# A change to a kernel

A Trainium2 kernel in raw Bass. Each change is traced through the code before it is run; then its result is given, and at the end why.

## The inputs

From the reference program:

~~~python
D_MODEL = 2048
BATCH = 1
SEQ = 256
DEPTH = 2
N_A_LAYERS = max(1, DEPTH // 2)
N_B_LAYERS = DEPTH - N_A_LAYERS
D_SGU = D_MODEL
SGU_CHUNK = 128
SGU_GROUPS = 16
SGU_GROUP_DIM = D_SGU // SGU_GROUPS
HEAD_DIM = 128
N_HEADS = D_MODEL // HEAD_DIM
MOBA_BLOCK = 256
MOBA_TOPK = 3
Q_CHUNK = 8
D_FF = -(-8 * D_MODEL // (3 * 256)) * 256
EPS = 1e-6
kernel_name = "yoco_sgu_moba_hybrid"
_drawn_inputs = setup_inputs
def setup_inputs(seed: int = 0) -> dict:
    key = jax.random.key(seed)
    ks = iter(jax.random.split(key, 32))
    f32 = jnp.float32
    nrm = lambda shape, scale: jax.random.normal(next(ks), shape, f32) * scale
    gain = lambda shape: 1.0 + 0.02 * jax.random.normal(next(ks), shape, f32)
    return {
        "x": jax.random.normal(next(ks), (BATCH, SEQ, D_MODEL), f32),
        "a_norm": gain((N_A_LAYERS, D_MODEL)),
        "a_w_in": nrm((N_A_LAYERS, D_MODEL, 2 * D_SGU), D_MODEL ** -0.5),
        "a_ln_g": gain((N_A_LAYERS, D_SGU)),
        "a_ln_b": nrm((N_A_LAYERS, D_SGU), 0.02),
        "a_w_s": nrm((N_A_LAYERS, SGU_GROUPS, SGU_CHUNK, SGU_CHUNK), SGU_CHUNK ** -0.5),
        "a_b_s": gain((N_A_LAYERS, SGU_GROUPS, SGU_CHUNK)),
        "a_w_out": nrm((N_A_LAYERS, D_SGU, D_MODEL), D_SGU ** -0.5),
        "kv_norm": gain((D_MODEL,)),
        "w_k": nrm((D_MODEL, D_MODEL), D_MODEL ** -0.5),
        "w_v": nrm((D_MODEL, D_MODEL), D_MODEL ** -0.5),
        "k_norm": gain((HEAD_DIM,)),
        "b_norm": gain((N_B_LAYERS, D_MODEL)),
        "b_w_q": nrm((N_B_LAYERS, D_MODEL, D_MODEL), D_MODEL ** -0.5),
        "b_q_norm": gain((N_B_LAYERS, HEAD_DIM)),
        "b_w_o": nrm((N_B_LAYERS, D_MODEL, D_MODEL), D_MODEL ** -0.5),
        "ffn_norm": gain((DEPTH, D_MODEL)),
        "ffn_w_gate": nrm((DEPTH, D_MODEL, D_FF), D_MODEL ** -0.5),
        "ffn_w_up": nrm((DEPTH, D_MODEL, D_FF), D_MODEL ** -0.5),
        "ffn_w_down": nrm((DEPTH, D_FF, D_MODEL), D_FF ** -0.5),
    }
def setup_inputs(seed=0):
    import zlib
    import numpy as np
    out = dict(_drawn_inputs(seed))
    spreads = {}
    factors = {'a_norm': 3.049,
     'a_ln_g': 7.11,
     'a_ln_b': 6.998,
     'a_b_s': 4.636,
     'kv_norm': 8.0,
     'k_norm': 8.0,
     'b_norm': 8.0,
     'b_q_norm': 8.0,
     'ffn_norm': 3.37}
    for name, (base, spread) in spreads.items():
        noise = np.random.default_rng([zlib.crc32(name.encode()), seed]).standard_normal(out[name].shape)
        drawn = base * np.exp(spread * noise) if base else spread * noise
        out[name] = __import__('jax').numpy.asarray(drawn.astype(out[name].dtype))
    for name, factor in factors.items():
        out[name] = (out[name] * factor).astype(out[name].dtype)
    return out
~~~

## The kernel

This version passes the check below. Parts that the changes do not touch are left out, as marked.

~~~python
from contextlib import ExitStack
import concourse.bass as bass
from concourse import mybir
F32 = mybir.dt.float32
F32R = mybir.dt.float32r
ACT = mybir.ActivationFunctionType
ALU = mybir.AluOpType
AX_X = mybir.AxisListType.X
P = 128
CH = 512
HG = 2
RAW = 4
RING = 4
EPS = 1e-6
NEG = -1e30
class Tally:
# ... lines 17 to 24 left out
    def wait(self):
        count = self.base + self.n
        self.engine.wait_ge(self.sem, count if self.i is None else self.i * self.per + count)
    def enter(self, i, per, first=0):
# ... lines 29 to 33 left out
def yoco_kernel(nc, x, a_norm, a_w_in, a_ln_g, a_ln_b, a_w_s, a_b_s, a_w_out, kv_norm, w_k, w_v, k_norm,
                b_norm, b_w_q, b_q_norm, b_w_o, ffn_norm, ffn_w_gate, ffn_w_up, ffn_w_down, out):
    _, S, D = x.shape
    F = ffn_w_gate.shape[2]
    G = a_w_s.shape[1]
    TT = S // P
    KB = D // P
    FB = F // P
    NC = D // CH
    NF = F // CH
    HPC = CH // P
# ... lines 45 to 48 left out
    hg_before, slot_before = {}, {}
    hg, slots = 0, [0] * RAW
    for name, units, kb in PHASES:
        hg_before[name], slot_before[name] = hg, list(slots)
        hg += units * kb // HG
        per_body = (1 if kb == KB else 2) * kb // (2 * HG)
        for g in range(units * kb // (2 * HG)):
# ... lines 56 to 61 stand in the diff
    w_gate_k = [ffn_w_gate[n, :, :].rearrange("(k p) n -> p k n", p=P) for n in range(2)]
    w_up_k = [ffn_w_up[n, :, :].rearrange("(k p) n -> p k n", p=P) for n in range(2)]
    w_down_k = [ffn_w_down[n, :, :].rearrange("(k p) n -> p k n", p=P) for n in range(2)]
    w_v_k = w_v.rearrange("(k p) n -> p k n", p=P)
    w_k_k = w_k.rearrange("(k p) n -> p k n", p=P)
    w_q_k = b_w_q[0, :, :].rearrange("(k p) n -> p k n", p=P)
    w_o_k = b_w_o[0, :, :].rearrange("(k p) n -> p k n", p=P)
    x_tiles = x[0, :, :].rearrange("(t p) n -> p t n", p=P)
    out_tiles = out[0, :, :].rearrange("(t p) n -> p t n", p=P)
    with ExitStack() as ctx:
# ... lines 72 to 76 left out
        w_hi = sb("w_hi", [P, RING, HG, CH], F32R)
        w_lo = sb("w_lo", [P, RING, HG, CH], F32R)
        a_hi = sb("a_hi", [P, KB, S], F32R)
        a_lo = sb("a_lo", [P, KB, S], F32R)
        res = sb("res", [P, TT, D], F32)
        stage = sb("stage", [P, TT, CH], F32)
        ident = sb("ident", [P, P], F32)
        junk_b = sb("junk_b", [P, CH], mybir.dt.bfloat16)
        gains = sb("gains", [P, 6 * KB], F32)
# ... lines 86 to 97 left out
        A_NORM, KV_NORM, B_NORM, FFN0, FFN1, B_S = (n * KB for n in range(6))
        with ExitStack() as part:
# ... lines 100 to 102 left out
            ln_gain = sb("ln_gain", [P, D], F32, part)
            ln_bias = sb("ln_bias", [P, D], F32, part)
            w_sT = sb("w_sT", [P, G, P], F32, part)
            u_nat = sb("u_nat", [P, TT, CH], F32, part)
        with ExitStack() as part:
            w_s_nat = sb("w_s_nat", [P, G, P], F32, part)
            junk_a = sb("junk_a", [P, D], F32, part)
            rows = sb("rows", [6 * KB, P], F32, part)
# ... lines 111 to 113 left out
        with ExitStack() as part:
            o_hi = sb("o_hi", [P, KB, S], F32R, part)
            o_lo = sb("o_lo", [P, KB, S], F32R, part)
# ... lines 117 to 119 left out
            kT = sb("kT", [P, HPC, S], F32, part)
            qT = sb("qT", [P, HPC, S], F32, part)
            sq_nat = sb("sq_nat", [P, TT, HPC, P], F32, part)
            mask = sb("mask", [P, 3, P], F32, part)
            score = sb("score", [P, 3, P], F32, part)
            prob = sb("prob", [P, 3, P], F32, part)
# ... lines 126 to 131 stand in the diff
        w_used = sem("w_used")
        staged = sem("staged")
        transposed = sem("transposed")
        lhs_hi = sem("lhs_hi")
        lhs_lo = sem("lhs_lo")
        res_saved = sem("res_saved")
        x_landed = [sem(f"x_landed{c}") for c in range(NC)]
        rows_landed, ws_landed, ln_landed = sem("rows_landed"), sem("ws_landed"), sem("ln_landed")
        hgain_landed = sem("hgain_landed")
        ident_ready, mask_ready, ws_masked = sem("ident_ready"), sem("mask_ready"), sem("ws_masked")
        rows_transposed, gains_ready = sem("rows_transposed"), sem("gains_ready")
# ... lines 143 to 152 left out
        scored, maxed, exped = sem("scored"), sem("maxed"), sem("exped")
        probT_done, probT_ready, pv_done, head_out = sem("probT_done"), sem("probT_ready"), sem("pv_done"), sem("head_out")
# ... lines 155 to 157 left out
        @block.sync
        def _(sp):
            def load(slot, src, prev_hg):
# ... lines 161 to 175 stand in the diff
                load_unit(w_in_u, i * CH, i * 8 + hg_before["u"])
            with sp.Fori(0, NC) as i:
                load_unit(w_out_k, i * CH, i * 8 + hg_before["wout"])
            def gate_up(layer):
                base = hg_before[f"gu{layer}"]
# ... lines 181 to 183 left out
            def down(layer):
                base = hg_before[f"down{layer}"]
                per = FB // 4
                for c0 in range(0, NC, 2):
                    for g in range(2 * per):
                        hg0 = base + c0 * FB // HG + 2 * g
                        back = 2 if g < 2 and c0 else 6
# ... lines 191 to 195 left out
            base = hg_before["qkv"]
            load_unit(w_v_k, 0, base, after_down=True)
            load_unit(w_k_k, 0, base + 8)
            load_unit(w_q_k, 0, base + 16)
            with sp.Fori(1, NC) as i:
# ... lines 201 to 207 stand in the diff
            for c in range(NC):
                sp.wait_ge(staged, batches["out"] + c + 1 - NC)
                sp.dma_start(out_tiles[:, :, c * CH:(c + 1) * CH], res[:, :, c * CH:(c + 1) * CH])\
                    .then_inc(stored, 16)
            sp.wait_ge(stored, 16 * NC)
        @block.gpsimd
        def _(pool):
# ... lines 215 to 220 left out
            pool.wait_ge(ws_landed, 16)
            nc.gpsimd.affine_select(out=w_s_nat[:, :, :], in_=w_s_nat[:, :, :], compare_op=ALU.is_ge, fill=0.0,
                                    base=0, pattern=[[0, G], [-1, P]], channel_multiplier=1).then_inc(ws_masked, 1)
            def inverse_root(dst, src, scale, eps, done):
                step.inc(nc.gpsimd.tensor_scalar(dst, src, scale, eps, ALU.mult, ALU.add))
                step.wait()
                nc.gpsimd.tensor_tensor(dst, dst, power[:, 0:dst.shape[1]], ALU.pow).then_inc(done, 1)
# ... lines 228 to 240 left out
            def head_norms(i):
                for n, (scale, eps) in enumerate(((1.0 / P, EPS), (1.0, EPS * P))):
                    pool.wait_ge(kq_ss, i * 2 + (n + 1))
                    src = head_ss[:, n, :, :].rearrange("p t h -> p (t h)")
                    dst = head_rs[:, n, :, :].rearrange("p t h -> p (t h)")
# ... lines 246 to 250 left out
        def _(act):
            step = Tally(act, act_step)
            slot_n = list(slot_before["v"])
            def split(m, j, slot_count=None, gain=None):
# ... lines 255 to 257 left out
                if not (isinstance(m, int) and m < RING):
                    act.wait_ge(w_used, m - (RING - 1))
                src = raw[:, raw_slot, (j % 2) * HG:(j % 2 + 1) * HG, :]
                dst = w_hi[:, j % RING, :, :]
                if gain is None:
                    nc.scalar.activation(dst, src, ACT.Copy).then_inc(hi_split, 1)
                    return
                for k in range(HG):
                    kb = HG * (j % (KB // HG)) + k
# ... lines 267 to 269 left out
            def unit(m0, counts, hooks, j0=0, n=KB // HG, gain=None):
                for j in range(n):
                    split(m0 + j, j0 + j, counts[j // 2], gain)
                    for work in hooks.get(j, ()):
                        work()
            def landed(units, i=None, per=1, n=0):
                return [((slot_n[s] + n + 1) * 16) if i is None else i * (16 * per) + (slot_n[s] + n + 1) * 16
                        for s in range(RAW)]
# ... lines 278 to 293 stand in the diff
                act.wait_ge(staged, b + 1 - NC)
                nc.scalar.activation(res[:, :, c * CH:(c + 1) * CH], stage[:, :, :], ACT.Copy)
                step.inc(nc.scalar.activation(junk_b[:, :], stage[:, 0, :], ACT.Square,
                                              accum_out=sums[:, n, 0, c:c + 1]))
# ... lines 298 to 316 stand in the diff
                for t in range(TT):
                    ins = nc.scalar.activation(v_nat[:, t, c * CH:(c + 1) * CH], acc[c % 2][t][:, :],
# ... lines 319 to 324 stand in the diff
                    ins = nc.scalar.activation(junk_a[:, :], res[:, t, :], ACT.Square,
                                               accum_out=sums[:, 0, t, 0:1])
                    if t < TT - 1:
# ... lines 328 to 335 stand in the diff
                for n, bank in enumerate((tr[0], tr[1], acc[2][0], acc[2][1])):
                    ins = nc.scalar.activation(w_sT[:, 4 * n:4 * n + 4, :].rearrange("p g s -> p (g s)"),
                                               bank[:, :], ACT.Copy)
                ins.then_inc(wsT_ready, 1)
            def read_u(c):
                act.wait_ge(w_used, hg_before["u"] + 8 * (c + 1))
                if c:
                    act.wait_ge(staged, c)
# ... lines 344 to 359 left out
            def gate_up(layer, norm, last_save, last_lhs):
                base, b0 = hg_before[f"gu{layer}"], batches[f"h{layer}"]
                def read_gate(i):
                    act.wait_ge(w_used, i * 16 + (base + 8))
# ... lines 364 to 407 left out
            def read_val(i):
                act.wait_ge(w_used, i * 24 + (base + 8))
# ... lines 410 to 414 left out
            def read_kq(i, n):
                act.wait_ge(w_used, i * 24 + (base + 16 + 8 * n))
                dst = (k_nat, q_nat)[n]
                for t in range(TT):
                    ins = nc.scalar.activation(dst[:, t, :, :].rearrange("p h d -> p (h d)"), acc[1 + n][t][:, :],
                                               ACT.Copy, scale=rstd[:, 2, t:t + 1])
                ins.then_inc(kq_raw, 1)
                act.wait_ge(kq_raw, i * 2 + (n + 1))
                if n == 0:
                    if not isinstance(i, int):
                        act.wait_ge(kq_ss, i * 2)
                else:
                    act.wait_ge(kq_ss, i * 2 + 1)
                nc.scalar.activation(sq_nat[:, :, :, :].rearrange("p t h d -> p (t h d)"),
                                     dst[:, :, :, :].rearrange("p t h d -> p (t h d)"), ACT.Square)\
                    .then_inc(kq_squared, 1)
            def take_kqT(i, n):
                act.wait_ge(kq_transposed, i * 2 + (n + 1))
                dst = (kT, qT)[n]
                for j in range(2):
                    ins = nc.scalar.activation(dst[:, 2 * j:2 * j + 2, :].rearrange("p h s -> p (h s)"),
                                               tr[j][:, :], ACT.Copy, scale=head_gain[:, n:n + 1])
                ins.then_inc(kq_ready, 1)
            def exps(i, h):
                act.wait_ge(maxed, i * HPC + (h + 1))
                for t, (a, b) in enumerate(((0, 1), (1, 3))):
                    ins = nc.scalar.activation(prob[:, a:b, :].rearrange("p n s -> p (n s)"),
                                               score[:, a:b, :].rearrange("p n s -> p (n s)"), ACT.Exp,
                                               bias=neg_max[:, t:t + 1], accum_out=row_sum[:, t:t + 1])
                ins.then_inc(exped, 1)
            def take_probT(i, h):
                act.wait_ge(probT_done, i * HPC + (h + 1))
                nc.scalar.activation(probT[:, :, :].rearrange("p n s -> p (n s)"), tr[1][:, 0:3 * P], ACT.Copy)\
                    .then_inc(probT_ready, 1)
            def o_hi_part(i):
                lhs_hi_part(i + batches["o"], o_hi, i * HPC)
# ... lines 451 to 457 left out
            def qkv_body(i, first):
                ii = None if first else i
                hooks = {} if first else attention_hooks(i - 1)
                hooks[3] = [lambda: save_chunk(2, NC - 1, batches["x2"] + NC - 1)] if first else [lambda: read_kq(i - 1, 1)]
                if first:
# ... lines 463 to 469 stand in the diff
            qkv_body(0, True)
# ... lines 471 to 490 stand in the diff
            down(1)
        @block.vector
        def _(dve):
            step = Tally(dve, dve_step)
            def split(m, j, gain=None):
                dve.wait_ge(hi_split, m + 1)
                src = raw[:, j // 2 % RAW, (j % 2) * HG:(j % 2 + 1) * HG, :]
                hi, lo = w_hi[:, j % RING, :, :].bitcast(F32), w_lo[:, j % RING, :, :]
                if gain is None:
                    nc.vector.tensor_tensor(lo, src, hi, ALU.subtract).then_inc(lo_split, 1)
                    return
                for k in range(HG):
                    kb = HG * (j % (KB // HG)) + k
                    ins = nc.vector.scalar_tensor_tensor(
                        out=lo[:, k, :], in0=src[:, k, :], scalar=gains[:, gain + kb:gain + kb + 1],
                        in1=hi[:, k, :], op0=ALU.mult, op1=ALU.subtract)
                ins.then_inc(lo_split, 1)
            def unit(m0, hooks, j0=0, n=KB // HG, gain=None):
                for j in range(n):
# ... lines 510 to 527 stand in the diff
            def add_residual(phase, n_hg, c, b, saved, in_place=False):
                dve.wait_ge(w_used, hg_before[phase] + n_hg * (c + 1))
                if not in_place:
                    dve.wait_ge(transposed, b)
                    if saved:
                        dve.wait_ge(res_saved, saved)
                for t in range(TT):
                    old = res[:, t, c * CH:(c + 1) * CH]
                    ins = nc.vector.tensor_tensor(old if in_place else stage[:, t, :], acc[c % 2][t][:, :], old,
                                                  ALU.add)
                ins.then_inc(staged, 1)
            def total_squares(n, saved):
# ... lines 540 to 547 stand in the diff
            def v_stats(c):
                dve.wait_ge(v_ready, c + 1)
                for t in range(TT):
                    step.inc(nc.vector.bn_stats(ln_stats[:, t, c, :], v_nat[:, t, c * CH:(c + 1) * CH]))
                if c == NC - 1:
                    step.wait()
                    for t in range(TT):
                        ins = nc.vector.bn_aggr(ln_mv[:, t, :], ln_stats[:, t, :, :].rearrange("p c s -> p (c s)"))
                    ins.then_inc(mv_ready, 1)
            def layer_norm(c):
                dve.wait_ge(ln_rstd_ready, 1)
                dve.wait_ge(ln_landed, 32)
# ... lines 560 to 570 left out
            def gate(c):
# ... lines 572 to 574 left out
                for t in range(TT):
                    for g in range(HPC):
                        cols = slice(g * P, (g + 1) * P)
                        col = B_S + HPC * c + g
                        ins = nc.vector.scalar_tensor_tensor(
# ... lines 580 to 587 stand in the diff
                else:
                    hooks = {5: [lambda c=c: layer_norm(c)],
                             7: [lambda c=c: gate(c - 1),
                                 lambda c=c: lhs_lo_part(batches["gated"] + c - 1, g_hi, g_lo, HPC * (c - 1))]}
                unit(hg_before["u"] + 8 * c, hooks)
# ... lines 593 to 600 left out
            def gate_up(layer, norm, first_hooks):
                base, b0 = hg_before[f"gu{layer}"], batches[f"h{layer}"]
                def hidden(i, u_end):
                    dve.wait_ge(w_used, u_end)
# ... lines 605 to 609 left out
                    ins.then_inc(staged, 1)
# ... lines 611 to 641 left out
            def square_sums(i, n):
                dve.wait_ge(kq_squared, i * 2 + (n + 1))
                nc.vector.tensor_reduce(head_ss[:, n, :, :], sq_nat[:, :, :, :], AX_X, ALU.add).then_inc(kq_ss, 1)
            def norm_heads(i, n):
                dve.wait_ge(kq_rs, i * 2 + (n + 1))
                nat = (k_nat, q_nat)[n][:, :, :, :].rearrange("p t h d -> p (t h) d")
                rs = head_rs[:, n, :, :].rearrange("p t (h a) -> p (t h) a", a=1).to_broadcast([P, TT * HPC, P])
                nc.vector.tensor_tensor(nat, nat, rs, ALU.mult).then_inc(kq_normed, 1)
            def maxima(i, h):
                dve.wait_ge(scored, i * HPC + (h + 1))
                step.inc(nc.vector.tensor_tensor(score[:, :, :].rearrange("p n s -> p (n s)"), tr[0][:, 0:3 * P],
                                                 mask[:, :, :].rearrange("p n s -> p (n s)"), ALU.add))
                step.wait()
                for t, (a, b) in enumerate(((0, 1), (1, 3))):
                    ins = nc.vector.tensor_reduce(neg_max[:, t:t + 1], score[:, a:b, :].rearrange("p n s -> p (n s)"),
                                                  AX_X, ALU.max, negate=True)
                ins.then_inc(maxed, 1)
            def head_output(i, h):
                dve.wait_ge(exped, i * HPC + (h + 1))
                step.inc(nc.vector.reciprocal(row_inv[:, :], row_sum[:, :]))
                step.wait()
                dve.wait_ge(pv_done, i * HPC + (h + 1))
                if h == 0:
# ... lines 665 to 671 stand in the diff
                lhs_lo_part(i + batches["o"], o_hi, o_lo, i * HPC)
            def attention_hooks(i):
                hooks = {4: [lambda: square_sums(i, 1)], 6: [lambda: norm_heads(i, 1)], 11: [lambda: maxima(i, 0)]}
                for h in range(HPC):
                    hooks[14 + 3 * h] = [lambda h=h: head_output(i, h)]
# ... lines 677 to 680 left out
            def qkv_body(i, first):
# ... lines 682 to 689 left out
                for n, gain in enumerate((KV_NORM, KV_NORM, B_NORM)):
                    unit(i * 24 + (base + 8 * n),
                         {j - 8 * n: f for j, f in hooks.items() if 8 * n <= j < 8 * n + 8}, gain=gain)
            qkv_body(0, True)
            dve.wait_ge(mask_ready, 2)
            with dve.Fori(1, NC) as i:
# ... lines 696 to 715 stand in the diff
                    lambda: lhs_lo_part(batches["x3"] + NC - 1, a_hi, a_lo, HPC * (NC - 1), FFN1)]})
            down(1, hidden)
# ... lines 718 to 769 stand in the diff
            ins.then_inc(wsT_done, 1)
            def mix(c):
                pe.wait_ge(ln_done, c + 1)
                if c == 0:
                    pe.wait_ge(wsT_ready, 1)
                pe.wait_ge(lhs_lo, batches["gated"] + c)
# ... lines 776 to 789 left out
            last = batches["gated"] + NC - 1
# ... lines 791 to 794 left out
            with pe.Fori(1, NC // 2) as i:
                for s in range(2):
                    pe.wait_ge(staged, i * 2 + (batches["x1"] - NC + s - 1))
                    unit(i * 16 + (hg_before["wout"] + 8 * s), g_hi, g_lo, s,
                         {3: [lambda s=s: transpose_batch(i * 2 + (batches["x1"] + s - 1))]})
            def gate_up(layer):
                base, b0 = hg_before[f"gu{layer}"], batches[f"h{layer}"]
                with pe.Fori(0, NF) as i:
                    pe.wait_ge(staged, i + (b0 - 1 - NC))
                    unit(i * 16 + base, a_hi, a_lo, 0, {3: [lambda: transpose_batch(i + (b0 - 1))]}, {0: b0 - 1, 6: b0})
                    pe.wait_ge(staged, i + (b0 - NC))
                    unit(i * 16 + (base + 8), a_hi, a_lo, 1)
                    pe.wait_ge(silu_ready, i + (NF * layer + 1))
            def down(layer):
# ... lines 809 to 811 left out
                pe.wait_ge(staged, b0 - NC)
                unit(base + n, h_hi, h_lo, 1, {3: [lambda: transpose_batch(b0)]} if layer == 0 else {}, j0=n, n=n)
                with pe.Fori(1, NC // 2) as i:
                    for s in range(2):
                        pe.wait_ge(staged, i * 2 + (b0 - NC + s - 1))
                        unit(i * 2 * n + (base + n * s), h_hi, h_lo, s,
                             {3: [lambda s=s: transpose_batch(i * 2 + (b0 + s - 1))]} if layer == 0 else {},
                             j0=n * s, n=n)
            gate_up(0)
            down(0)
            def transpose_heads(i, n):
                pe.wait_ge(kq_normed, i * 2 + (n + 1))
                if n == 0:
                    pe.wait_ge(lhs_lo, i + batches["o"])
                else:
                    pe.wait_ge(kq_ready, i * 2 + 1)
                nat = (k_nat, q_nat)[n]
                for h in range(HPC):
                    for t in range(TT):
                        at = h % 2 * S + t * P
                        ins = nc.tensor.transpose(tr[h // 2][:, at:at + P], nat[:, t, h, :], ident[:, :])
                ins.then_inc(kq_transposed, 1)
            def scores(i, h):
# ... lines 835 to 846 stand in the diff
            def values(i, h):
                pe.wait_ge(probT_ready, i * HPC + (h + 1))
# ... lines 849 to 865 stand in the diff
                for n in range(3):
                    if not isinstance(i, int):
                        if n == 0:
# ... lines 869 to 871 left out
                    elif n < 2:
                        pe.wait_ge(staged, batches["x2"] + 3 + n - NC)
                    unit(i * 24 + (base + 8 * n), a_hi, a_lo, n,
                         {j - 8 * n: f for j, f in hooks.items() if 8 * n <= j < 8 * n + 8}, lhs_waits if n == 0 else {})
            b_last = batches["x2"] + NC - 1
# ... lines 877 to 901 stand in the diff
        "b_norm", "b_w_q", "b_q_norm", "b_w_o", "ffn_norm", "ffn_w_gate", "ffn_w_up", "ffn_w_down"]
def kernel(**inputs):
    import numpy as _np
# ... lines 905 to 909 left out
    for name in _INS:
        a = _np.ascontiguousarray(inputs[name])
        arrays[f"in_{name}_dram"] = a
        args.append(nc.dram_tensor(f"in_{name}_dram", a.shape, _mybir.dt.from_np(a.dtype), kind="ExternalInput").ap())
    shape = tuple(inputs["x"].shape)
    args.append(nc.dram_tensor("out_0_dram", shape, _mybir.dt.float32, kind="ExternalOutput").ap())
# ... lines 916 to 918 left out
~~~

## The check

Each version is built for the chip and then run in the instruction-level simulator with its race detector on. The run must end, and the outputs must be finite and agree with the reference within bounds. A version can fail by a data race, a semaphore race, a deadlock, NaN or inf, wrong values, a read of memory that it has not written, or a refusal by the build. The simulator fills memory that was never written with NaN and refuses most reads of bytes that still belong to an earlier tile. The race detector takes semaphore waits and drains, with what follows from them, as order. Queue order serves between TensorE's matmuls and transposes, except in the row-tile case below; on another engine it does not order a compute instruction's write after an earlier compute instruction's read, whatever the distance. It also counts as data races, when nothing orders them, two engines on one PSUM bank and 32-partition quadrant, reads included; two matmuls from different row tiles of one tiling mode into one bank and quadrant; and two Pool instructions in which different Q7 cores both read or both write the same 16 partitions, the cores being counted from each operand's start partition. A wait on an engine's compute instruction covers its earlier compute instructions. Most reads of SBUF or PSUM bytes last written under another tensor's name are refused, padding included.

## Change 1, to the kernel above

~~~diff
--- before.py
+++ after.py
@@ -56,6 +56,7 @@
             slots[g % per_body % RAW] += 1
     batches = {"x": 0, "gated": NC, "x1": 2 * NC, "h0": 3 * NC, "x2": 3 * NC + NF, "o": 4 * NC + NF,
                "x3": 5 * NC + NF, "h1": 6 * NC + NF, "out": 6 * NC + 2 * NF}
+    WO_FIRST = [(0, 0), (0, 1), (0, 2), (1, 0), (1, 1), (1, 2), (0, 3), (1, 3)]
     w_in_v = a_w_in[0, :, D:2 * D].rearrange("(k p) n -> p k n", p=P)
     w_in_u = a_w_in[0, :, 0:D].rearrange("(k p) n -> p k n", p=P)
     w_out_k = a_w_out[0, :, :].rearrange("(k p) n -> p k n", p=P)
@@ -126,6 +127,7 @@
             probT = sb("probT", [P, 3, P], F32, part)
         acc = [[ctx.enter_context(nc.psum_tensor(f"acc{s}_{t}", [P, CH], F32)) for t in range(TT)] for s in range(3)]
         tr = [ctx.enter_context(nc.psum_tensor(f"tr{j}", [P, CH], F32)) for j in range(2)]
+        x_banks = [tr, acc[2], acc[1], tr]
         raw_landed = [sem(f"raw_landed{s}") for s in range(RAW)]
         hi_split = sem("hi_split")
         lo_split = sem("lo_split")
@@ -161,15 +163,20 @@
                 if prev_hg is not None:
                     sp.wait_ge(lo_split, prev_hg)
                 sp.dma_start(raw[:, slot, :, :], src).then_inc(raw_landed[slot], 16)
-            def load_unit(w, col, hg0, first=False, after_down=False):
+            def load_unit(w, col, hg0, after_down=False):
                 for j in range(KB // 4):
-                    back = None if first else (2 if after_down and j < 2 else 6)
-                    load(j, w[:, 4 * j:4 * j + 4, bass.ds(col, CH)],
-                         None if back is None else hg0 + 2 * j - back)
-            for c in range(NC):
+                    back = 2 if after_down and j < 2 else 6
+                    load(j, w[:, 4 * j:4 * j + 4, bass.ds(col, CH)], hg0 + 2 * j - back)
+            for n, v in enumerate((a_norm[0, :], kv_norm, b_norm[0, :], ffn_norm[0, :], ffn_norm[1, :])):
+                sp.dma_start(rows[n * KB:(n + 1) * KB, :], v.rearrange("(k p) -> k p", p=P)).then_inc(rows_landed, 16)
+            sp.dma_start(rows[5 * KB:6 * KB, :], a_b_s[0, :, :]).then_inc(rows_landed, 16)
+            def load_x(c):
                 sp.dma_start(res[:, :, c * CH:(c + 1) * CH], x_tiles[:, :, c * CH:(c + 1) * CH])\
                     .then_inc(x_landed[c], 16)
-            load_unit(w_in_v, 0, 0, first=True)
+            for j, chunks in enumerate(((0,), (1, 2), (3,), ())):
+                for c in chunks:
+                    load_x(c)
+                load(j, w_in_v[:, 4 * j:4 * j + 4, 0:CH], None)
             with sp.Fori(1, NC) as i:
                 load_unit(w_in_v, i * CH, i * 8)
             with sp.Fori(0, NC) as i:
@@ -201,7 +208,9 @@
                 load_unit(w_v_k, i * CH, i * 24 + base)
                 load_unit(w_k_k, i * CH, i * 24 + (base + 8))
                 load_unit(w_q_k, i * CH, i * 24 + (base + 16))
-            with sp.Fori(0, NC) as i:
+            for n, (c, g) in enumerate(WO_FIRST):
+                load(n % RAW, w_o_k[:, 4 * g:4 * g + 4, c * CH:(c + 1) * CH], hg_before["wo"] + 2 * n - 6)
+            with sp.Fori(2, NC) as i:
                 load_unit(w_o_k, i * CH, i * 8 + hg_before["wo"])
             gate_up(1)
             down(1)
@@ -278,16 +287,16 @@
             def advance(units):
                 for s in range(RAW):
                     slot_n[s] += units
-            def lhs_hi_part(b, hi, kb, gain=None):
+            def lhs_hi_part(b, hi, kb, gain=None, banks=tr):
                 act.wait_ge(transposed, b + 1)
                 for j in range(2):
                     if gain is None:
                         dst = hi[:, bass.ds(kb + 2 * j, 2), :].rearrange("p k s -> p (k s)")
-                        ins = nc.scalar.activation(dst, tr[j][:, :], ACT.Copy)
+                        ins = nc.scalar.activation(dst, banks[j][:, :], ACT.Copy)
                     else:
                         for k in range(2):
                             kk = kb + 2 * j + k
-                            ins = nc.scalar.activation(hi[:, kk, :], tr[j][:, k * S:(k + 1) * S], ACT.Copy,
+                            ins = nc.scalar.activation(hi[:, kk, :], banks[j][:, k * S:(k + 1) * S], ACT.Copy,
                                                        scale=gains[:, gain + kk:gain + kk + 1])
                 ins.then_inc(lhs_hi, 1)
             def save_chunk(n, c, b):
@@ -298,19 +307,13 @@
                 step.wait()
                 nc.scalar.activation(junk_b[:, :], stage[:, 1, :], ACT.Square,
                                      accum_out=sums[:, n, 1, c:c + 1]).then_inc(res_saved, 1)
-            for n, v in enumerate((a_norm[0, :], kv_norm, b_norm[0, :], ffn_norm[0, :], ffn_norm[1, :])):
-                act.dma_start(rows[n * KB:(n + 1) * KB, :], v.rearrange("(k p) -> k p", p=P)).then_inc(rows_landed, 16)
-            act.dma_start(rows[5 * KB:6 * KB, :], a_b_s[0, :, :]).then_inc(rows_landed, 16)
-            act.dma_start(w_s_nat[:, :, :], a_w_s[0, :, :, :].rearrange("g t s -> t g s")).then_inc(ws_landed, 16)
-            act.dma_start(ln_gain[:, :], a_ln_g[0, :].partition_broadcast(P)).then_inc(ln_landed, 16)
-            act.dma_start(ln_bias[:, :], a_ln_b[0, :].partition_broadcast(P)).then_inc(ln_landed, 16)
             act.dma_start(head_gain[:, 0:1], k_norm.rearrange("(p a) -> p a", a=1)).then_inc(hgain_landed, 16)
             act.dma_start(head_gain[:, 1:2], b_q_norm[0, :].rearrange("(p a) -> p a", a=1)).then_inc(hgain_landed, 16)
             act.wait_ge(rows_transposed, 1)
-            nc.scalar.activation(gains[:, :], acc[2][0][:, 0:6 * KB], ACT.Copy).then_inc(gains_ready, 1)
+            nc.scalar.activation(gains[:, :], acc[0][0][:, 0:6 * KB], ACT.Copy).then_inc(gains_ready, 1)
             act.wait_ge(gains_ready, 1)
-            for c in range(NC):
-                lhs_hi_part(c, a_hi, HPC * c, A_NORM)
+            def x_hi_part(c):
+                lhs_hi_part(c, a_hi, HPC * c, A_NORM, x_banks[c])
             def read_v(c):
                 act.wait_ge(w_used, hg_before["v"] + 8 * (c + 1))
                 act.wait_ge(rstd_ready, 1)
@@ -319,6 +322,9 @@
                                                ACT.Gelu_apprx_tanh, scale=rstd[:, 0, t:t + 1])
                 ins.then_inc(v_ready, 1)
             def x_squares():
+                act.dma_start(w_s_nat[:, :, :], a_w_s[0, :, :, :].rearrange("g t s -> t g s")).then_inc(ws_landed, 16)
+                act.dma_start(ln_gain[:, :], a_ln_g[0, :].partition_broadcast(P)).then_inc(ln_landed, 16)
+                act.dma_start(ln_bias[:, :], a_ln_b[0, :].partition_broadcast(P)).then_inc(ln_landed, 16)
                 for t in range(TT):
                     for c in range(NC):
                         act.wait_ge(x_landed[c], 16)
@@ -328,8 +334,11 @@
                         step.inc(ins)
                         step.wait()
                 ins.then_inc(sums_ready, 1)
+            x_hi_part(0)
             for c in range(NC):
-                unit(hg_before["v"] + 8 * c, landed(NC, n=c), {3: [lambda c=c: read_v(c - 1) if c else x_squares()]})
+                hooks = {3: [lambda c=c: read_v(c - 1)]} if c else {
+                    0: [lambda: x_hi_part(1)], 1: [lambda: x_hi_part(2)], 2: [lambda: x_hi_part(3)], 3: [x_squares]}
+                unit(hg_before["v"] + 8 * c, landed(NC, n=c), hooks)
             advance(NC)
             def take_wsT():
                 act.wait_ge(wsT_done, 1)
@@ -463,7 +472,7 @@
                     hooks[7] = [lambda: lhs_hi_part(batches["x2"] + NC - 1, a_hi, HPC * (NC - 1))]
                     act.wait_ge(hgain_landed, 32)
                 hooks[11] = [lambda: read_val(i)] + hooks.get(11, [])
-                hooks[19] = [lambda: read_kq(i, 0)] + hooks.get(19, [])
+                hooks[19] = hooks.get(19, []) + [lambda: read_kq(i, 0)]
                 for n, gain in enumerate((KV_NORM, KV_NORM, B_NORM)):
                     unit(i * 24 + (base + 8 * n), landed(0, ii, 3, n),
                          {j - 8 * n: f for j, f in hooks.items() if 8 * n <= j < 8 * n + 8}, gain=gain)
@@ -471,20 +480,19 @@
             with act.Fori(1, NC) as i:
                 qkv_body(i, False)
             advance(3 * NC)
-            for c in range(NC):
-                if c == 0:
-                    def last_attention():
-                        read_kq(NC - 1, 1)
-                        for n in range(2):
-                            take_kqT(NC - 1, n)
-                        for h in range(HPC):
-                            exps(NC - 1, h)
-                            take_probT(NC - 1, h)
-                    hooks = {3: [last_attention, lambda: o_hi_part(NC - 1)]}
-                else:
-                    hooks = {3: [lambda c=c: save_chunk(3, c - 1, batches["x3"] + c - 1)],
-                             7: [lambda c=c: lhs_hi_part(batches["x3"] + c - 1, a_hi, HPC * (c - 1), FFN1)]}
-                unit(hg_before["wo"] + 8 * c, landed(NC, n=c), hooks)
+            g = NC - 1
+            hooks = {3: [lambda: read_kq(g, 1)], 4: [lambda: take_kqT(g, 0)], 6: [lambda: take_kqT(g, 1)]}
+            for h in range(HPC):
+                hooks[7 + 2 * h] = [lambda h=h: exps(g, h)]
+                hooks[8 + 2 * h] = [lambda h=h: take_probT(g, h)]
+            hooks[15] = [lambda: o_hi_part(g)]
+            unit(hg_before["wo"], [16 * (slot_n[n % RAW] + n // RAW + 1) for n in range(len(WO_FIRST))], hooks, n=16)
+            def x3(c):
+                return [lambda: save_chunk(3, c, batches["x3"] + c)]
+            def x3_hi(c):
+                return [lambda: lhs_hi_part(batches["x3"] + c, a_hi, HPC * c, FFN1)]
+            unit(hg_before["wo"] + 16, landed(NC, n=2), {3: x3(0), 7: x3_hi(0) + x3(1)})
+            unit(hg_before["wo"] + 24, landed(NC, n=3), {3: x3_hi(1) + x3(2), 7: x3_hi(2)})
             advance(NC)
             gate_up(1, 3, lambda: save_chunk(3, NC - 1, batches["x3"] + NC - 1),
                     lambda: lhs_hi_part(batches["x3"] + NC - 1, a_hi, HPC * (NC - 1), FFN1))
@@ -510,18 +518,18 @@
                     split(m0 + j, j0 + j, gain)
                     for work in hooks.get(j, ()):
                         work()
-            def lhs_lo_part(b, hi, lo, kb, gain=None):
+            def lhs_lo_part(b, hi, lo, kb, gain=None, banks=tr):
                 dve.wait_ge(lhs_hi, b + 1)
                 for j in range(2):
                     if gain is None:
                         h = hi[:, bass.ds(kb + 2 * j, 2), :].rearrange("p k s -> p (k s)").bitcast(F32)
                         dst = lo[:, bass.ds(kb + 2 * j, 2), :].rearrange("p k s -> p (k s)")
-                        ins = nc.vector.tensor_tensor(dst, tr[j][:, :], h, ALU.subtract)
+                        ins = nc.vector.tensor_tensor(dst, banks[j][:, :], h, ALU.subtract)
                     else:
                         for k in range(2):
                             kk = kb + 2 * j + k
                             ins = nc.vector.scalar_tensor_tensor(
-                                out=lo[:, kk, :], in0=tr[j][:, k * S:(k + 1) * S],
+                                out=lo[:, kk, :], in0=banks[j][:, k * S:(k + 1) * S],
                                 scalar=gains[:, gain + kk:gain + kk + 1], in1=hi[:, kk, :].bitcast(F32),
                                 op0=ALU.mult, op1=ALU.subtract)
                 ins.then_inc(lhs_lo, 1)
@@ -540,8 +548,8 @@
                 dve.wait_ge(res_saved, saved)
                 nc.vector.tensor_reduce(rstd[:, n, :], sums[:, n, :, :], AX_X, ALU.add).then_inc(ms_ready, 1)
             dve.wait_ge(gains_ready, 1)
-            for c in range(NC):
-                lhs_lo_part(c, a_hi, a_lo, HPC * c, A_NORM)
+            def x_lo_part(c):
+                lhs_lo_part(c, a_hi, a_lo, HPC * c, A_NORM, x_banks[c])
             def x_squares():
                 dve.wait_ge(sums_ready, 1)
                 nc.vector.tensor_copy(rstd[:, 0, :], sums[:, 0, :, 0]).then_inc(ms_ready, 1)
@@ -580,8 +588,11 @@
                             out=stage[:, t, cols], in0=tr[t][:, cols], scalar=gains[:, col:col + 1],
                             in1=u_nat[:, t, cols], op0=ALU.add, op1=ALU.mult)
                 ins.then_inc(staged, 1)
+            x_lo_part(0)
             for c in range(NC):
-                unit(hg_before["v"] + 8 * c, {3: [x_squares]} if c == 0 else {5: [lambda c=c: v_stats(c - 1)]})
+                hooks = {5: [lambda c=c: v_stats(c - 1)]} if c else {
+                    0: [lambda: x_lo_part(1)], 1: [lambda: x_lo_part(2)], 2: [lambda: x_lo_part(3)], 4: [x_squares]}
+                unit(hg_before["v"] + 8 * c, hooks)
             for c in range(NC):
                 if c == 0:
                     hooks = {5: [lambda: v_stats(NC - 1)], 7: [lambda: layer_norm(0)]}
@@ -665,7 +676,7 @@
                     dve.wait_ge(transposed, i + batches["o"])
                     dve.wait_ge(res_saved, 2 * NC)
                 for t in range(TT):
-                    ins = nc.vector.tensor_scalar(stage[:, t, h * P:(h + 1) * P], tr[0][:, t * P:(t + 1) * P],
+                    ins = nc.vector.tensor_scalar(stage[:, t, h * P:(h + 1) * P], tr[1][:, t * P:(t + 1) * P],
                                                   row_inv[:, t:t + 1], None, ALU.mult)
                 ins.then_inc(staged if h == HPC - 1 else head_out, 1)
             def o_lo_part(i):
@@ -696,20 +707,19 @@
                 step.enter(i, 2 * HPC, first=1)
                 qkv_body(i, False)
                 step.leave(NC)
-            def last_attention():
-                square_sums(NC - 1, 1)
-                norm_heads(NC - 1, 1)
-                for h in range(HPC):
-                    maxima(NC - 1, h)
-                    head_output(NC - 1, h)
-                o_lo_part(NC - 1)
-            for c in range(NC):
-                if c == 0:
-                    hooks = {3: [last_attention]}
-                else:
-                    hooks = {3: [lambda c=c: add_residual("wo", 8, c - 1, batches["x3"] + c - 1, 2 * NC + c - 1)],
-                             7: [lambda c=c: lhs_lo_part(batches["x3"] + c - 1, a_hi, a_lo, HPC * (c - 1), FFN1)]}
-                unit(hg_before["wo"] + 8 * c, hooks)
+            g = NC - 1
+            hooks = {4: [lambda: square_sums(g, 1)], 5: [lambda: norm_heads(g, 1)]}
+            for h in range(HPC):
+                hooks.setdefault(7 + 2 * h, []).append(lambda h=h: maxima(g, h))
+                hooks[9 + 2 * h] = [lambda h=h: head_output(g, h)]
+            hooks[15].append(lambda: o_lo_part(g))
+            unit(hg_before["wo"], hooks, n=16)
+            def x3(c):
+                return [lambda: add_residual("wo", 8, c, batches["x3"] + c, 2 * NC + c)]
+            def x3_lo(c):
+                return [lambda: lhs_lo_part(batches["x3"] + c, a_hi, a_lo, HPC * c, FFN1)]
+            unit(hg_before["wo"] + 16, {3: x3(0), 7: x3_lo(0) + x3(1)})
+            unit(hg_before["wo"] + 24, {3: x3_lo(1) + x3(2), 7: x3_lo(2)})
             hidden = gate_up(1, 3, {
                 3: [lambda: add_residual("wo", 8, NC - 1, batches["x3"] + NC - 1, 3 * NC - 1)],
                 7: [lambda: total_squares(3, 3 * NC),
@@ -718,52 +728,56 @@
             add_residual("down1", FB // HG, NC - 1, 0, 0, in_place=True)
         @block.tensor
         def _(pe):
+            def half_group(m, hi, lo, s, j, slot, n):
+                pe.wait_ge(lo_split, m + 1)
+                for k in range(HG):
+                    kb = HG * j + k
+                    for t in range(TT):
+                        tok = slice(t * P, (t + 1) * P)
+                        nc.tensor.matmul(acc[s][t][:, :], hi[:, kb, tok], w_hi[:, slot, k, :],
+                                         start=kb == 0, stop=False)
+                        nc.tensor.matmul(acc[s][t][:, :], hi[:, kb, tok], w_lo[:, slot, k, :],
+                                         start=False, stop=False)
+                        ins = nc.tensor.matmul(acc[s][t][:, :], lo[:, kb, tok], w_hi[:, slot, k, :],
+                                               start=False, stop=kb == HG * n - 1)
+                ins.then_inc(w_used, 1)
             def unit(m0, hi, lo, s, hooks={}, lhs_waits={}, j0=0, n=KB // HG):
                 for j in range(n):
                     if j in lhs_waits:
                         pe.wait_ge(lhs_lo, lhs_waits[j])
-                    pe.wait_ge(lo_split, m0 + j + 1)
-                    for k in range(HG):
-                        kb, slot = HG * j + k, (j0 + j) % RING
-                        first, last = kb == 0, kb == HG * n - 1
-                        for t in range(TT):
-                            tok = slice(t * P, (t + 1) * P)
-                            nc.tensor.matmul(acc[s][t][:, :], hi[:, kb, tok], w_hi[:, slot, k, :],
-                                             start=first, stop=False)
-                            nc.tensor.matmul(acc[s][t][:, :], hi[:, kb, tok], w_lo[:, slot, k, :],
-                                             start=False, stop=False)
-                            ins = nc.tensor.matmul(acc[s][t][:, :], lo[:, kb, tok], w_hi[:, slot, k, :],
-                                                   start=False, stop=last)
-                    ins.then_inc(w_used, 1)
+                    half_group(m0 + j, hi, lo, s, j, (j0 + j) % RING, n)
                     for work in hooks.get(j, ()):
                         work()
-            def transpose_batch(b, src=None):
+            def transpose_batch(b, src=None, banks=tr):
                 if src is None:
                     pe.wait_ge(staged, b + 1 - NC)
-                if not (isinstance(b, int) and b == 0):
                     pe.wait_ge(lhs_lo, b)
                 for j in range(2):
                     for k in range(2):
                         for t in range(TT):
                             blk = slice((2 * j + k) * P, (2 * j + k + 1) * P)
                             from_ = stage[:, t, blk] if src is None else src[:, t, blk]
-                            ins = nc.tensor.transpose(tr[j][:, k * S + t * P:k * S + (t + 1) * P], from_, ident[:, :])
+                            ins = nc.tensor.transpose(banks[j][:, k * S + t * P:k * S + (t + 1) * P], from_, ident[:, :])
                 ins.then_inc(transposed, 1)
             pe.wait_ge(ident_ready, 1)
             pe.wait_ge(rows_landed, 6 * 16)
-            nc.tensor.transpose(acc[2][0][:, 0:6 * KB], rows[:, :], ident[0:6 * KB, 0:6 * KB]).then_inc(rows_transposed, 1)
-            for c in range(NC):
+            nc.tensor.transpose(acc[0][0][:, 0:6 * KB], rows[:, :], ident[0:6 * KB, 0:6 * KB]).then_inc(rows_transposed, 1)
+            def transpose_x(c):
                 pe.wait_ge(x_landed[c], 16)
-                transpose_batch(c, res[:, :, c * CH:(c + 1) * CH])
-            pe.wait_ge(lhs_lo, NC)
-            unit(hg_before["v"], a_hi, a_lo, 0)
+                if c == NC - 1:
+                    pe.wait_ge(lhs_lo, 1)
+                transpose_batch(c, res[:, :, c * CH:(c + 1) * CH], x_banks[c])
+            transpose_x(0)
+            pe.wait_ge(gains_ready, 1)
+            unit(hg_before["v"], a_hi, a_lo, 0,
+                 {0: [lambda: transpose_x(1)], 1: [lambda: transpose_x(2)], 2: [lambda: transpose_x(3)]},
+                 {0: 1, 2: 2, 4: 3, 6: 4})
             unit(hg_before["v"] + 8, a_hi, a_lo, 1)
             with pe.Fori(1, NC // 2) as i:
                 for s in range(2):
                     pe.wait_ge(v_ready, i * 2 + (s - 1))
                     unit(i * 16 + (hg_before["v"] + 8 * s), a_hi, a_lo, s)
             pe.wait_ge(ws_masked, 1)
-            pe.wait_ge(gains_ready, 1)
             for n, bank in enumerate((tr[0], tr[1], acc[2][0], acc[2][1])):
                 for g in range(4):
                     ins = nc.tensor.transpose(bank[:, g * P:(g + 1) * P], w_s_nat[:, 4 * n + g, :], ident[:, :])
@@ -835,12 +849,14 @@
                 if h == 0:
                     pe.wait_ge(kq_ready, i * 2 + 2)
                 else:
-                    pe.wait_ge(head_out, i * (HPC - 1) + h)
+                    pe.wait_ge(maxed, i * HPC + h)
                 nc.tensor.matmul(tr[0][:, 0:P], qT[:, h, 0:P], kT[:, h, 0:P], start=True, stop=True)
                 nc.tensor.matmul(tr[0][:, P:3 * P], qT[:, h, P:2 * P], kT[:, h, 0:2 * P],
                                  start=True, stop=True).then_inc(scored, 1)
             def transpose_probs(i, h):
                 pe.wait_ge(exped, i * HPC + (h + 1))
+                if h:
+                    pe.wait_ge(head_out, i * (HPC - 1) + h)
                 for n in range(3):
                     ins = nc.tensor.transpose(tr[1][:, n * P:(n + 1) * P], prob[:, n, :], ident[:, :])
                 ins.then_inc(probT_done, 1)
@@ -849,17 +865,16 @@
                 if h == 0:
                     pe.wait_ge(val_ready, i + 1)
                 v = [val[:, t, bass.ds(i * CH + h * P, P)] for t in range(TT)]
-                nc.tensor.matmul(tr[0][:, 0:P], probT[:, 0, :], v[0], start=True, stop=True)
-                nc.tensor.matmul(tr[0][:, P:2 * P], probT[:, 1, :], v[0], start=True, stop=False)
-                nc.tensor.matmul(tr[0][:, P:2 * P], probT[:, 2, :], v[1], start=False, stop=True).then_inc(pv_done, 1)
+                nc.tensor.matmul(tr[1][:, 0:P], probT[:, 0, :], v[0], start=True, stop=True)
+                nc.tensor.matmul(tr[1][:, P:2 * P], probT[:, 1, :], v[0], start=True, stop=False)
+                nc.tensor.matmul(tr[1][:, P:2 * P], probT[:, 2, :], v[1], start=False, stop=True).then_inc(pv_done, 1)
             def attention_hooks(i):
-                hooks = {3: [lambda: transpose_heads(i, 0)], 5: [lambda: transpose_heads(i, 1)], 7: [lambda: scores(i, 0)]}
+                hooks = {3: [lambda: transpose_heads(i, 0)], 5: [lambda: transpose_heads(i, 1)]}
                 for h in range(HPC):
+                    hooks.setdefault(7 + 3 * h, []).append(lambda h=h: scores(i, h))
                     hooks[9 + 3 * h] = [lambda h=h: transpose_probs(i, h)]
                     hooks[10 + 3 * h] = [lambda h=h: values(i, h)]
-                    if h < HPC - 1:
-                        hooks[10 + 3 * h].append(lambda h=h: scores(i, h + 1))
-                hooks[20] = [lambda: transpose_batch(i + batches["o"])]
+                hooks[21] = [lambda: transpose_batch(i + batches["o"])]
                 return hooks
             base = hg_before["qkv"]
             def qkv_body(i, hooks, lhs_waits):
@@ -877,25 +892,29 @@
             qkv_body(0, {3: [lambda: transpose_batch(b_last)]}, {0: b_last, 6: b_last + 1})
             with pe.Fori(1, NC) as i:
                 qkv_body(i, attention_hooks(i - 1), {})
-            def last_attention():
-                g = NC - 1
-                transpose_heads(g, 1)
-                for h in range(HPC):
-                    scores(g, h)
-                    transpose_probs(g, h)
-                    values(g, h)
-                transpose_batch(batches["o"] + g)
-            last_o = batches["o"] + NC - 1
+            g = NC - 1
+            hooks = {1: [lambda: transpose_heads(g, 0)], 2: [lambda: transpose_heads(g, 1)]}
+            for h in range(HPC):
+                hooks.setdefault(3 + 2 * h, []).append(lambda h=h: scores(g, h))
+                hooks[4 + 2 * h] = [lambda h=h: transpose_probs(g, h)]
+                hooks.setdefault(5 + 2 * h, []).insert(0, lambda h=h: values(g, h))
+            hooks[11].append(lambda: transpose_batch(batches["o"] + g))
+            pe.wait_ge(lhs_lo, batches["o"] + g)
             pe.wait_ge(val_ready, NC)
-            unit(hg_before["wo"], o_hi, o_lo, 0,
-                 {1: [lambda: transpose_heads(NC - 1, 0)], 3: [last_attention]}, {0: last_o, 6: last_o + 1})
             pe.wait_ge(kq_raw, 2 * NC - 1)
-            unit(hg_before["wo"] + 8, o_hi, o_lo, 1, {3: [lambda: transpose_batch(batches["x3"])]})
-            with pe.Fori(1, NC // 2) as i:
-                for s in range(2):
-                    pe.wait_ge(staged, i * 2 + (batches["x3"] - NC + s - 1))
-                    unit(i * 16 + (hg_before["wo"] + 8 * s), o_hi, o_lo, s,
-                         {3: [lambda s=s: transpose_batch(i * 2 + (batches["x3"] + s - 1))]})
+            for n, (c, kg) in enumerate(WO_FIRST):
+                if kg == 3 and c == 0:
+                    pe.wait_ge(lhs_lo, batches["o"] + NC)
+                for j in range(2):
+                    half_group(hg_before["wo"] + 2 * n + j, o_hi, o_lo, c, 2 * kg + j, (2 * n + j) % RING, KB // HG)
+                    for work in hooks.get(2 * n + j, ()):
+                        work()
+            def x3(c):
+                return [lambda: transpose_batch(batches["x3"] + c)]
+            pe.wait_ge(staged, batches["x3"] - NC + 1)
+            unit(hg_before["wo"] + 16, o_hi, o_lo, 0, {3: x3(0), 7: x3(1)})
+            pe.wait_ge(staged, batches["x3"] - NC + 2)
+            unit(hg_before["wo"] + 24, o_hi, o_lo, 1, {3: x3(2)})
             gate_up(1)
             down(1)
 _INS = ["x", "a_norm", "a_w_in", "a_ln_g", "a_ln_b", "a_w_s", "a_b_s", "a_w_out", "kv_norm", "w_k", "w_v", "k_norm",
~~~

### Trace

1. Hunks in order.
- `WO_FIRST`: eight (column chunk, k-quarter) pairs.
- `x_banks = [tr, acc[2], acc[1], tr]`: banks for the x transposes.
- SP: `rows` DMAs move here; x chunks interleave with the first four `raw` loads; the first eight w_o loads follow `WO_FIRST`, then `Fori(2, NC)`.
- ACT: `lhs_hi_part` takes `banks`; gains come from `acc[0][0]`; w_s and ln DMAs move into `x_squares`; x parts become hooks; hook 19 is reordered; the last attention spreads over a 16-step unit; x3 is rescheduled.
- DVE: the mirror of these; `head_output` reads `tr[1]`.
- PE: `half_group`; x transposes as hooks; attention values go to `tr[1]`; `scores` waits on `maxed`, `transpose_probs` on `head_out`; the o transpose moves to hook 21; the wo loop is interleaved.

2. SP start. Six `rows` DMAs raise `rows_landed` to 96, which is what `pe.wait_ge(rows_landed, 6 * 16)` asks. Loads j=0..3 go to slots 0..3 with no wait, one increment each, as `first=True` gave. x chunks keep one semaphore each. The raw counts per slot are unchanged.

3. Gains bank. PE writes `acc[0][0]`, ACT copies it out and increments `gains_ready`, and PE waits `gains_ready` before `unit(hg_before["v"], a_hi, a_lo, 0, ...)` writes `acc[0]`. Meanwhile `transpose_x(0)` writes `tr`, another bank. The removed later `gains_ready` wait is thus replaced by an earlier one on PE.

4. Does the first unit deadlock? PE transposes chunk 0 and waits `lhs_lo` 1. ACT does `x_hi_part(0)`, split 0, then waits `transposed` 2. DVE does `x_lo_part(0)`, split 0, giving `lo_split` 1. PE runs half-group 0 and transposes chunk 1. ACT and DVE proceed to split 1; PE runs half-group 1 (kb 2,3, still chunk 0) and transposes chunk 2. Half-group 2 waits `lhs_lo` 2, which DVE has raised before split 2. PE then transposes chunk 3. Half-groups 4 and 6 wait 3 and 4, given by `x_lo_part(2)` and `x_lo_part(3)`. ACT split 4 needs `w_used` 1. No cycle.

5. Bank reuse in that unit. Chunk 3 returns to `tr` after `lhs_lo` 1, so DVE's read is finished, and ACT's read precedes it through `lhs_hi`. `acc[1]` is written by the second unit after PE passed `lhs_lo` 4, so chunk 2's reads are done. `acc[2]` and `tr` are later written by the w_s transposes, after the same wait. The Trainium skill says that a bank and quadrant may not be touched by two engines at once; each bank is handed over by these waits.

6. Moved DMAs. `w_s_nat`, `ln_gain` and `ln_bias` are now issued at ACT's hook 3. Pool waits `ws_landed` and DVE `ln_landed` 32 before reading. Pool reaches the rstd root only after `ws_landed`, and `read_v(0)` is at hook 3 of the next unit, so neither closes a cycle. Pool's `ident_ready` code lies in lines left out; the printed wait on `ws_landed` follows six unseen lines, and nothing printed places the identity after it.

7. Attention in `tr[1]`. `values(h)` overwrites `tr[1]` after `probT_ready`, when ACT's copy is complete. DVE reads it after `pv_done`. `transpose_probs(h+1)` overwrites it after `head_out` reaches i*3+h+1, exactly heads 0..h. For h=0, `scores` had waited `kq_ready` i*2+2, so `take_kqT` has left both `tr` banks. The two start flags in `values` fall on disjoint columns; the second opens after the first group has finished, so no open sum loses its bits.

8. `tr[0]`: could `scores(h+1)` overwrite scores still being read? It waits `maxed` i*4+h+1, raised after the add that reads `tr[0]` was waited on by `step.wait()`. The add is therefore done. `transpose_batch` waits `staged`, which follows `maxima(3)` and `head_output(3)` on DVE.

9. The lost `head_out` wait also protected `row_sum`. ACT's `exps(h+1)` waits `maxed` for head h+1. In the last unit DVE hook 9 is `head_output(0)` then `maxima(1)`, and the reciprocal is waited on inside `head_output`, so `row_sum` is free. `prob` is free because `take_probT(h)` waited for the PE transposes. In the loop body DVE's later maxima are in lines left out; the earlier `scores` needed `head_out` first, which forces `maxima(h+1)` after `head_output(h)` there.

10. Hooks 19 and 21 in the loop. ACT's attention work at 19 now precedes `read_kq(i, 0)`. DVE can only use `kq_squared` of that read after ACT's hook 19; PE's hook 15 needs `head_out` from DVE hook 17, whose split needs `w_used` 14. PE passes `values(1)` at 13. The o transpose at 21 waits for DVE hook 23, whose split needs `w_used` 20; PE has 22. ACT's o part is unseen, but it already had to follow split 23.

11. w_o loads. Load n waits `lo_split` wo+2n-6 and uses slot n%4: n=0 wo-6, n=4 wo+2, n=7 wo+8. Each slot gets two loads, matching ACT's `slot_n + n // RAW + 1`; `landed(NC, n=2)` then asks the third. PE slot `(2n+j)%4` matches ACT and DVE's `j % RING`. k index `2*kg+j`: (0,3) ends with kb 15 and `stop`; (1,0) starts `acc[1]`. Accumulation is complete for both columns.

12. Last attention, relative counts. PE hook 1 transposes K; hook 2 needs DVE hook 5, whose split needs `w_used` 2, and ACT hook 4, needing 1; PE has 3. Hook 3 needs ACT hook 6 (3 of 4). Hook 4 needs ACT and DVE hook 7 (4 of 5). Hook 5, `values(0)` then `scores(1)`, needs ACT hook 8 (5 of 6). The pattern repeats by two, to hook 10 with ACT hook 13 (10 of 11), and hook 11: `values(3)` needs ACT 14 (11 of 12), the o transpose needs DVE 15 (12 of 12). This is the tightest, and it holds. Half-group 12 waits `lhs_lo` o+4, given by DVE hook 15. Before hook 1, `val_ready` NC and `kq_raw` 7 free `acc[0]` and `acc[1]`; `acc[2]` is untouched until `read_kq(g, 1)` has read it.

13. Does `add_residual("wo", 8, 0, ...)` read `acc[0]` too early? Its own wait is wo+8, yet column 0 ends at half-group 13, `w_used` wo+14. It sits at hook 3 of the unit at wo+16, after split 19, whose `hi_split` came after ACT waited `w_used` wo+16. The order follows transitively, for column 1 too.

14. x3 pipeline. PE waits `staged` for residual 0 before rewriting `acc[0]`; DVE reaches it with `w_used` 16. Hook 3 transposes x3(0); hook 7 on ACT and DVE takes it, then residual 1 and its save; PE hook 7 transposes x3(1) after `lhs_lo` x3+1. PE waits residual 1 before `acc[1]`. In the next unit, hook 3 takes x3(1) and residual 2 (`w_used` wo+24), PE hook 3 transposes x3(2), hook 7 takes it. `stage` is guarded by `transposed` and `res_saved`. `gate_up(1)` finds residual 2 staged and x3(3) still to do, as before.

15. Weighing: no fault found. The riskiest access is residual 0 reading interleaved `acc[0]`, closed by `act.wait_ge(w_used, m - (RING - 1))` through `hi_split`; the tightest progress is DVE hook 15 against PE hook 11. The forecast is a pass, with the left-out hook positions as the remaining doubt.

Verdict before the run: it passes the check (chance of passing: 86 in 100).

### Result

The version passed the check.

## Why change 1 passed

A near version deadlocked:

~~~text
DeadlockException: Deadlock detected!
simulate(): machine quiescent with 56 timeline(s) still parked — deadlock:
  core 0 I-2405: parked on SemWait { wait: SyncWait { sync_type: semaphore, id: 109, ant_name: Some("lhs_hi"), wait_mode: sem_ge_imm, wait_value: Some(4), wait_reg: None }, receive_overhead_ns: 7 }
  core 0 I-3994: parked on SemWait { wait: SyncWait { sync_type: semaphore, id: 105, ant_name: Some("lo_split"), wait_mode: sem_ge_imm, wait_value: Some(4), wait_reg: None }, receive_overhead_ns: 29 }
[cut]
~~~

From that version to this one:

~~~diff
--- before.py
+++ after.py
@@ -771,5 +771,5 @@
             pe.wait_ge(gains_ready, 1)
             unit(hg_before["v"], a_hi, a_lo, 0,
-                 {0: [lambda: transpose_x(1)], 1: [lambda: transpose_x(2)], 3: [lambda: transpose_x(3)]},
+                 {0: [lambda: transpose_x(1)], 1: [lambda: transpose_x(2)], 2: [lambda: transpose_x(3)]},
                  {0: 1, 2: 2, 4: 3, 6: 4})
             unit(hg_before["v"] + 8, a_hi, a_lo, 1)
~~~

PE's first unit now makes its own later left operand between half-groups, so each transpose must sit where the other two engines do not already hold back the half-group in front of it. Chunk 3 has no slack.

On ACT and DVE chunk 3 is hook 2, ahead of split 3: `2: [lambda: x_hi_part(3)]` waits `transposed` 4, and `2: [lambda: x_lo_part(3)]` waits `lhs_hi` 4. PE issues it at `2: [lambda: transpose_x(3)]`, after half-group 2. That half-group needs `lhs_lo` 2, which DVE raises in its hook 0, and `lo_split` 3, which DVE's split 2 raises before its hook. `transpose_x(3)` also waits `lhs_lo` 1, long met.

The near version had `3: [lambda: transpose_x(3)]`. Half-group 3 came first and waits `lo_split` 4 through `pe.wait_ge(lo_split, m + 1)`. DVE raises that only in split 3, behind `lhs_hi` 4; ACT raises that only after `transposed` 4; PE raises that only after half-group 3. The message prints two of these waits, `lhs_hi` 4 and `lo_split` 4; the third is likely among the cut ones. The rule comes from the code: each engine runs its hooks and splits in program order, so these waits form a ring.

On a chip. No chip run of this version is shown, and a pass in the simulator leaves that open.

The trace in hindsight. The forecast was right. Step 4 decided it: its walk puts the chunk 3 transpose after half-group 2 and finds "No cycle", though it does not spell out that ACT and DVE withhold split 3 until then. Step 15 instead names residual 0 and DVE hook 15 against PE hook 11; that margin is also zero (`w_used` 12 needed, 12 given) and holds.

Step 6 rests partly on the unseen Pool lines, and steps 9 and 10 on left-out hook positions; the pass settles those doubts for the simulator only.

To carry over. When preparation of an operand is threaded as hooks through a pipelined unit on several engines, list for each hook the step it follows on the producer and the step it holds back on each consumer. The producer's hook must not follow a step that needs the split the consumers hold back.
